# A change to a kernel

A Trainium2 kernel in Tile for eight cores. Each change is traced through the code before it is run; then its result is given, and at the end why.

## The inputs

From the reference program:

~~~python
D_MODEL = 1024
BATCH = 1
SEQ = 512
DEPTH = 2
N_MIXERS = 2
D_FF = 2816
CONV_WIDTH = 3
MLSTM_HEADS = 4
MLSTM_QK_DIM = D_MODEL // 2 // MLSTM_HEADS
MLSTM_V_DIM = D_MODEL // MLSTM_HEADS
MLSTM_CHUNK = 64
MLSTM_IN_DIM = 2 * MLSTM_HEADS * MLSTM_QK_DIM + 2 * MLSTM_HEADS * MLSTM_V_DIM + 2 * MLSTM_HEADS
NORM_EPS = 1e-6
kernel_name = "hybrid_shortconv_mlstm_macaron"
_drawn_inputs = setup_float32
def setup_float32(seed: int = 0) -> dict:
    key = jax.random.key(0)
    ks = jax.random.split(key, 20)
    D, F = D_MODEL, D_FF
    n_conv = (DEPTH + 1) // 2
    n_ml = DEPTH // 2
    nrm = lambda k, shape, scale: jax.random.normal(k, shape, jnp.float32) * scale
    forget_bias = jnp.linspace(3.0, 6.0, MLSTM_HEADS, dtype=jnp.float32)
    b_gates = jnp.concatenate([
        nrm(ks[10], (n_ml, MLSTM_HEADS), 0.1),
        forget_bias[None, :] + nrm(ks[11], (n_ml, MLSTM_HEADS), 0.1)], axis=-1)
    return {
        "x": nrm(ks[0], (BATCH, SEQ, D), 1.0),
        "norm_g": 1.0 + nrm(ks[1], (DEPTH, 3, D), 0.02),
        "ffn_w_gate": nrm(ks[2], (DEPTH, 2, D, F), D ** -0.5),
        "ffn_w_up": nrm(ks[3], (DEPTH, 2, D, F), D ** -0.5),
        "ffn_w_down": nrm(ks[4], (DEPTH, 2, F, D), F ** -0.5),
        "conv_w_in": nrm(ks[5], (n_conv, D, 3 * D), D ** -0.5),
        "conv_w": nrm(ks[6], (n_conv, CONV_WIDTH, D), CONV_WIDTH ** -0.5),
        "conv_w_out": nrm(ks[7], (n_conv, D, D), D ** -0.5),
        "mlstm_w_in": nrm(ks[8], (n_ml, D, MLSTM_IN_DIM), D ** -0.5),
        "mlstm_b_gates": b_gates,
        "mlstm_head_norm": 1.0 + nrm(ks[12], (n_ml, MLSTM_HEADS, MLSTM_V_DIM), 0.02),
        "mlstm_w_out": nrm(ks[9], (n_ml, D, D), D ** -0.5),
        "final_norm_g": 1.0 + nrm(ks[13], (D,), 0.02),
    }
def setup_float32(seed=0):
    import zlib
    import numpy as np
    out = dict(_drawn_inputs(seed))
    spreads = {}
    factors = {}
    for name, (base, spread) in spreads.items():
        noise = np.random.default_rng([zlib.crc32(name.encode()), seed]).standard_normal(out[name].shape)
        drawn = base * np.exp(spread * noise) if base else spread * noise
        out[name] = __import__('jax').numpy.asarray(drawn.astype(out[name].dtype))
    for name, factor in factors.items():
        out[name] = (out[name] * factor).astype(out[name].dtype)
    return out
def setup_inputs():
    return {k: jnp.asarray(v).astype(jnp.bfloat16) for k, v in setup_float32(0).items()}
~~~

## The kernel

This version passes the check below. Lines that stand in the diff are not repeated here, as marked.

~~~python
import concourse.bass as bass
from concourse import mybir
from concourse.masks import make_identity
BF = mybir.dt.bfloat16
F32 = mybir.dt.float32
# ... lines 6 to 12 stand in the diff
    return {
        "ffn_w_gate": (None, None, None, s8),
        "ffn_w_up": (None, None, None, s8),
        "ffn_w_down": (None, None, s8, None),
        "conv_w": (None, None, s8),
        "conv_w_out": (None, s8, None),
        "mlstm_head_norm": (None, ("core_a", "core_b"), "hbm"),
        "mlstm_w_out": (None, s8, None),
    }
def kernel(tc, ins, outs):
    from contextlib import ExitStack
# ... lines 24 to 35 stand in the diff
    pid_v = nc.vector.partition_id()
    def sync_dep(inst, on, why):
        tc.add_manual_dep(
            inst.ins,
            on.ins.name,
            mybir.DependencyInfo(mybir.DependencyClass.Sync, mybir.DependencyReason.DATA),
# ... lines 42 to 49 stand in the diff
    nc.scalar.dma_start(out=prm[48:56, :], in_=ins["final_norm_g"].rearrange("(k p) -> k p", p=128))
    nc.scalar.dma_start(out=prm[56:59, :], in_=ins["conv_w"][0])
    nc.scalar.dma_start(out=prm[59:60, :], in_=ins["mlstm_head_norm"][0])
    bgall = const.tile([128, 8], BF, name="bgall")
    nc.scalar.dma_start(out=bgall[:], in_=ins["mlstm_b_gates"][0:1, :].to_broadcast([128, 8]))
# ... lines 55 to 62 stand in the diff
        us = ins["ffn_w_up"][l, j].rearrange("(k p) f -> p k f", p=128)
        ds = ins["ffn_w_down"][l, j]
# ... lines 65 to 72 stand in the diff
    def conv_weights():
        w = wpool.tile([128, 3, 8, 128], BF, name="wci")
        wo = wpool.tile([128, 1024], BF, name="wco")
        W["ci"], W["co"] = w, wo
        src = ins["conv_w_in"][0].rearrange("(k p) f -> p k f", p=128)
        res = []
        for c in (1, 2, 0):
            res.append(lambda c=c: nc.sync.dma_start(out=w[:, c], in_=src[:, :, bass.ds(pid_sp * 128 + c * 1024, 128)]))
        res.append(lambda: nc.sync.dma_start(out=wo[:], in_=ins["conv_w_out"][0]))
        return res
    def mlstm_weights():
        wq = wpool.tile([128, 8, 128], BF, name="wq")
        wk = wpool.tile([128, 8, 128], BF, name="wk")
        wv = wpool.tile([128, 8, 258], BF, name="wv")
        wo = wpool.tile([128, 8, 128], BF, name="wo")
        wout = wpool.tile([128, 1024], BF, name="wmo")
        gall = wpool.tile([128, 8, 8], BF, name="gall")
        W.update(mq=wq, mk=wk, mv=wv, mo=wo, mout=wout)
        src = ins["mlstm_w_in"][0].rearrange("(k p) f -> p k f", p=128)
        head = pid_sp // 2
        other = pid_sp + 1 - (pid_sp % 2) * 2
        head_v = pid_v // 2
        def gates():
            i = nc.sync.dma_start(out=gall[:], in_=src[:, :, 3072:3080])
            nc.vector.tensor_copy(out=wv[:, :, 256:257], in_=gall[:, :, bass.ds(head_v, 1)])
            nc.vector.tensor_copy(out=wv[:, :, 257:258], in_=gall[:, :, bass.ds(head_v + 4, 1)])
            return i
        return [
            gates,
            lambda: nc.sync.dma_start(out=wv[:, :, 0:128], in_=src[:, :, bass.ds(pid_sp * 128 + 1024, 128)]),
            lambda: nc.sync.dma_start(out=wv[:, :, 128:256], in_=src[:, :, bass.ds(other * 128 + 1024, 128)]),
            lambda: nc.sync.dma_start(out=wq[:], in_=src[:, :, bass.ds(head * 128, 128)]),
            lambda: nc.sync.dma_start(out=wk[:], in_=src[:, :, bass.ds(head * 128 + 512, 128)]),
# ... lines 106 to 123 stand in the diff
    ident = const.tile([128, 128], BF, name="ident")
    make_identity(nc, ident[:])
    identf = const.tile([128, 128], F32, name="identf")
    make_identity(nc, identf[:])
    ones = const.tile([128, 128], BF, name="ones")
    nc.vector.memset(ones[:], 1.0)
    tri = const.tile([128, 128], F32, name="tri")
    nc.gpsimd.memset(tri[:], 1.0)
    nc.gpsimd.affine_select(out=tri[:], in_=tri[:], compare_op=ALU.is_ge, fill=0.0, base=0, pattern=[[1, 128]], channel_multiplier=-1)
# ... lines 133 to 140 stand in the diff
    nc.vector.tensor_copy(out=bg[:, 1:2], in_=bgall[:, bass.ds(hv + 4, 1)])
    gps = psm.tile([128, 64], BF, name="gps", tag="sm")
# ... lines 143 to 411 stand in the diff
~~~

## The check

Each version is built for the chip and then run in the instruction-level simulator with its race detector on. The run must end, and the outputs must be finite and agree with the reference within bounds. A version can fail by a data race, a semaphore race, a deadlock, NaN or inf, wrong values, a read of memory that it has not written, or a refusal by the build. The simulator fills memory that was never written with NaN and refuses most reads of bytes that still belong to an earlier tile. Tile gives a tile its slot at its first write; tiles of one tag take their slots in the order in which the code first writes them, while other ready work may be reordered; a deadlock over slots is found when the kernel is built.

## Change 1, to the kernel above

~~~diff
--- before.py
+++ after.py
@@ -6,7 +6,10 @@
 ACT = mybir.ActivationFunctionType
 ALU = mybir.AluOpType
 AX = mybir.AxisListType
-BLOCKS = [(0, 256), (256, 256)]
+NB = 4
+T = 128
+TS = 16
+I32 = mybir.dt.int32
 EPS = 1e-6
 def input_shard_spec():
     s8 = ("core_a", "core_b", "hbm")
@@ -24,12 +27,10 @@
     with ExitStack() as st:
         _body(st, tc, tc.nc, ins, outs[0])
 def _body(st, tc, nc, ins, out):
-    NB = len(BLOCKS)
-    FT = [(0, 128), (128, 128), (256, 96)]
     const = st.enter_context(tc.sbuf_pool(name="const", bufs=1))
     wpool = st.enter_context(tc.sbuf_pool(name="wts", bufs=1))
     xch = st.enter_context(tc.sbuf_pool(name="xch", bufs=1))
-    work = st.enter_context(tc.sbuf_pool(name="work", bufs=2))
+    work = st.enter_context(tc.sbuf_pool(name="work", bufs=3))
     psum = st.enter_context(tc.psum_pool(name="psum", bufs=6))
     psm = st.enter_context(tc.psum_pool(name="psm", bufs=2))
     pid_sp = nc.sync.partition_id()
@@ -42,8 +43,9 @@
             reason=why,
         )
     x_sb = const.tile([128, 4, 1024], BF, name="x_sb")
-    for j in range(4):
+    def load_x(j):
         nc.sync.dma_start(out=x_sb[:, j, :], in_=ins["x"][0, j * 128 : (j + 1) * 128, :])
+    load_x(0)
     prm = const.tile([64, 128], BF, name="prm")
     nc.vector.memset(prm[:], 0.0)
     nc.scalar.dma_start(out=prm[0:48, :], in_=ins["norm_g"].rearrange("l j (k p) -> (l j k) p", p=128))
@@ -55,8 +57,10 @@
     W = {}
     chunks = []
     def ffn_weights(l, j):
-        g = wpool.tile([128, 8, 352], BF, name=f"wg{l}{j}")
-        u = wpool.tile([128, 8, 352], BF, name=f"wu{l}{j}")
+        g = wpool.tile([128, 8, 384], BF, name=f"wg{l}{j}")
+        u = wpool.tile([128, 8, 384], BF, name=f"wu{l}{j}")
+        nc.gpsimd.memset(g[:, :, 352:384], 0.0)
+        nc.gpsimd.memset(u[:, :, 352:384], 0.0)
         d = wpool.tile([128, 3, 1024], BF, name=f"wd{l}{j}")
         W["g", l, j], W["u", l, j], W["d", l, j] = g, u, d
         gs = ins["ffn_w_gate"][l, j].rearrange("(k p) f -> p k f", p=128)
@@ -65,8 +69,10 @@
         res = []
         for h in range(2):
             k = slice(4 * h, 4 * h + 4)
-            res.append(lambda k=k: nc.sync.dma_start(out=g[:, k, :], in_=gs[:, k, :]))
-            res.append(lambda k=k: nc.sync.dma_start(out=u[:, k, :], in_=us[:, k, :]))
+            res.append(lambda k=k: nc.sync.dma_start(out=g[:, k, 0:352], in_=gs[:, k, :]))
+        for h in range(2):
+            k = slice(4 * h, 4 * h + 4)
+            res.append(lambda k=k: nc.sync.dma_start(out=u[:, k, 0:352], in_=us[:, k, :]))
         res.append(lambda: nc.sync.dma_start(out=d[:, 0:2, :], in_=ds[0:256].rearrange("(m p) f -> p m f", p=128)))
         res.append(lambda: nc.sync.dma_start(out=d[0:96, 2, :], in_=ds[256:352]))
         return res
@@ -106,18 +112,23 @@
             lambda: nc.sync.dma_start(out=wo[:], in_=src[:, :, bass.ds(pid_sp * 128 + 2048, 128)]),
             lambda: nc.sync.dma_start(out=wout[:], in_=ins["mlstm_w_out"][0]),
         ]
-    for c in ffn_weights(0, 0):
+    first = ffn_weights(0, 0)
+    for c in first[:4]:
         c()
-    xo = []
-    for b, (t0, T) in enumerate(BLOCKS):
-        ts = T // 8
-        t = const.tile([ts, 1024], BF, name=f"xo{b}")
-        nc.sync.dma_start(out=t[:], in_=ins["x"][0, bass.ds(pid_sp * ts + t0, ts), :])
-        xo.append(t)
+    load_x(1)
+    for c in first[4:]:
+        c()
+    load_x(2)
+    load_x(3)
+    xo = const.tile([NB * TS, 1024], BF, name="xo")
+    nc.sync.dma_start(
+        out=xo[:].rearrange("(b r t) d -> b r t d", b=NB, r=1),
+        in_=ins["x"][0].rearrange("(b r t) d -> b r t d", b=NB, r=8)[:, bass.ds(pid_sp, 1), :, :],
+    )
     for c in conv_weights():
         c()
     chunks += ffn_weights(0, 1) + ffn_weights(1, 0) + mlstm_weights() + ffn_weights(1, 1)
-    def feed(trigger, n=2):
+    def feed(trigger, n=1):
         for _ in range(n):
             if chunks:
                 sync_dep(chunks.pop(0)(), trigger, "weights behind the exchange")
@@ -133,8 +144,6 @@
     big = const.tile([128, 128], F32, name="big")
     nc.gpsimd.memset(big[:], 0.0)
     nc.gpsimd.affine_select(out=big[:], in_=big[:], compare_op=ALU.is_ge, fill=1e30, base=0, pattern=[[1, 128]], channel_multiplier=-1)
-    mhalf = const.tile([128, 512], F32, name="mhalf")
-    nc.gpsimd.memset(mhalf[:], -0.5)
     bg = const.tile([128, 2], F32, name="bg")
     hv = pid_v // 2
     nc.vector.tensor_copy(out=bg[:, 0:1], in_=bgall[:, bass.ds(hv, 1)])
@@ -143,269 +152,260 @@
     nc.tensor.transpose(gps[:], prm[:], ident[0:64, 0:64])
     gT = const.tile([128, 64], F32, name="gT")
     nc.vector.tensor_copy(out=gT[:], in_=gps[:])
-    rs_dst = [xch.tile([128, 8, T], BF, name=f"rsd{b}") for b, (_, T) in enumerate(BLOCKS)]
-    ag_dst = [xch.tile([128, 8, T], BF, name=f"agd{b}") for b, (_, T) in enumerate(BLOCKS)]
-    x0 = ag_dst
-    hres = [const.tile([128, T], F32, name=f"hres{b}") for b, (_, T) in enumerate(BLOCKS)]
-    ss0 = const.tile([128, 4], F32, name="ss0")
-    r0 = const.tile([128, 4], F32, name="r0")
-    for j in range(4):
+    rs_dst = [xch.tile([128, 8, 8 * TS], BF, name=f"rsd{b}") for b in range(NB)]
+    ag_dst = [xch.tile([128, 8, 8 * TS], BF, name=f"agd{b}") for b in range(NB)]
+    hres = const.tile([128, NB, 8 * TS], F32, name="hres")
+    def rsqrt(src, scale, w, tag):
+        x = work.tile([128, w], F32, name="qx", tag=tag + "x")
+        xh = work.tile([128, w], F32, name="qh", tag=tag + "h")
+        y = work.tile([128, w], F32, name="qy", tag=tag + "y")
+        a = work.tile([128, w], F32, name="qa", tag=tag + "a")
+        v = nc.vector
+        v.tensor_scalar(out=x[:], in0=src, scalar1=scale, scalar2=EPS, op0=ALU.mult, op1=ALU.add)
+        v.tensor_scalar(out=xh[:], in0=x[:], scalar1=-0.5, scalar2=None, op0=ALU.mult)
+        v.tensor_scalar(out=a[:].bitcast(I32), in0=x[:].bitcast(I32), scalar1=1, scalar2=None, op0=ALU.logical_shift_right)
+        v.tensor_scalar(out=y[:].bitcast(I32), in0=a[:].bitcast(I32), scalar1=-1.0, scalar2=float(0x5F3759DF), op0=ALU.mult, op1=ALU.add)
+        for _ in range(2):
+            v.tensor_tensor(out=a[:], in0=y[:], in1=y[:], op=ALU.mult)
+            v.tensor_tensor(out=a[:], in0=a[:], in1=xh[:], op=ALU.mult)
+            v.scalar_tensor_tensor(out=y[:], in0=a[:], scalar=1.5, in1=y[:], op0=ALU.add, op1=ALU.mult)
+        return y
+    def first_norm(j):
+        ss = work.tile([128, 1], F32, name="ss0", tag="ss0")
         junk = work.tile([128, 1024], BF, name="junk", tag="junk")
-        nc.scalar.activation(out=junk[:], in_=x_sb[:, j, :], func=ACT.Square, accum_out=ss0[:, j : j + 1])
-        nc.vector.tensor_scalar(out=r0[:, j : j + 1], in0=ss0[:, j : j + 1], scalar1=1.0 / 1024, scalar2=EPS, op0=ALU.mult, op1=ALU.add)
-        nc.gpsimd.tensor_tensor(out=r0[:, j : j + 1], in0=r0[:, j : j + 1], in1=mhalf[:, 0:1], op=ALU.pow)
-        nc.vector.tensor_scalar(out=x_sb[:, j, :], in0=x_sb[:, j, :], scalar1=r0[:, j : j + 1], scalar2=None, op0=ALU.mult)
-        b = next(i for i, (t0, T) in enumerate(BLOCKS) if t0 <= j * 128 < t0 + T)
-        t0, T = BLOCKS[b]
-        ts = T // 8
-        R0, nR = (j * 128 - t0) // ts, 128 // ts
-        xv = x0[b][:].rearrange("p r (k t) -> p r k t", t=ts)
+        nc.scalar.activation(out=junk[:], in_=x_sb[:, j, :], func=ACT.Square, accum_out=ss[:])
+        r = rsqrt(ss[:], 1.0 / 1024, 1, "n0")
+        xn = work.tile([128, 1024], BF, name="xn", tag="junk")
+        nc.vector.tensor_scalar(out=xn[:], in0=x_sb[:, j, :], scalar1=r[:], scalar2=None, op0=ALU.mult)
+        xv = ag_dst[j][:].rearrange("p r (k t) -> p k r t", t=TS)
+        for h in range(2):
+            tp = psum.tile([128, 4, 128], BF, name="tp", tag="acc")
+            for q in range(4):
+                k = 4 * h + q
+                nc.tensor.transpose(tp[:, q, :], xn[:, k * 128 : (k + 1) * 128], ident[:])
+            for q in range(4):
+                k = 4 * h + q
+                o = xv[:, k, :, :]
+                i = tp[:, q, :].rearrange("p (r t) -> p r t", t=TS)
+                if q % 2:
+                    nc.scalar.activation(out=o, in_=i, func=ACT.Copy, scale=gT[:, k : k + 1])
+                else:
+                    nc.vector.tensor_scalar(out=o, in0=i, scalar1=gT[:, k : k + 1], scalar2=None, op0=ALU.mult)
+    def first_residual():
+        hp = psm.tile([128, 8, NB, TS], BF, name="hp", tag="sm")
         for k in range(8):
-            tp = psum.tile([128, 128], BF, name="tp", tag="acc")
-            nc.tensor.transpose(tp[:], x_sb[:, j, k * 128 : (k + 1) * 128], ident[:])
-            o = xv[:, R0 : R0 + nR, k, :]
-            i = tp[:].rearrange("p (r t) -> p r t", t=ts)
-            if k % 2:
-                nc.scalar.activation(out=o, in_=i, func=ACT.Copy, scale=gT[:, k : k + 1])
-            else:
-                nc.vector.tensor_scalar(out=o, in0=i, scalar1=gT[:, k : k + 1], scalar2=None, op0=ALU.mult)
-    for b, (t0, T) in enumerate(BLOCKS):
-        ts = T // 8
-        hp = psm.tile([128, T], BF, name="hp", tag="sm")
+            nc.tensor.transpose(hp[:, k].rearrange("p b t -> p (b t)"), xo[:, k * 128 : (k + 1) * 128], ident[0 : NB * TS, 0 : NB * TS])
+        nc.vector.tensor_copy(out=hres[:].rearrange("p b (k t) -> p k b t", k=8), in_=hp[:])
+    def project(ps, w, src):
         for k in range(8):
-            nc.tensor.transpose(hp[:, k * ts : (k + 1) * ts], xo[b][:, k * 128 : (k + 1) * 128], ident[0:ts, 0:ts])
-        nc.vector.tensor_copy(out=hres[b][:], in_=hp[:])
-    def xT(src, b, k):
-        ts = BLOCKS[b][1] // 8
-        return src[:, :, k * ts : (k + 1) * ts]
-    def project(ps, w, src, b):
-        for k in range(8):
-            nc.tensor.matmul(ps, lhsT=w(k), rhs=xT(src, b, k), start=(k == 0), stop=(k == 7))
-    def project_out(b, lhs, rhs, nm):
-        T = BLOCKS[b][1]
-        ts = T // 8
-        send = work.tile([128, 8, 8, ts], BF, name="send", tag="send")
-        for kk in range(4):
-            ps = psum.tile([128, 2, T], F32, name="po", tag="acc")
-            for q in range(2):
-                k = kk * 2 + q
+            nc.tensor.matmul(ps, lhsT=w(k), rhs=src[:, :, k * TS : (k + 1) * TS], start=(k == 0), stop=(k == 7))
+    def project_out(lhs, rhs, nm):
+        send = work.tile([128, 8, 8, TS], BF, name="send", tag="send")
+        for h in range(2):
+            ps = psum.tile([128, 4, T], F32, name="po", tag="acc")
+            for q in range(4):
+                k = 4 * h + q
                 for m in range(nm):
                     nc.tensor.matmul(ps[:, q, :], lhsT=lhs(m, k), rhs=rhs(m), start=(m == 0), stop=(m == nm - 1))
-            for q in range(2):
-                k = kk * 2 + q
-                o = send[:, :, k, :]
-                i = ps[:, q, :].rearrange("p (s t) -> p s t", s=8)
-                if q == 0:
-                    nc.scalar.copy(out=o, in_=i)
-                else:
-                    nc.vector.tensor_copy(out=o, in_=i)
+            o = send[:, :, 4 * h : 4 * h + 4, :]
+            i = ps[:].rearrange("p k (s t) -> p s k t", s=8)
+            if h == 0:
+                nc.scalar.copy(out=o, in_=i)
+            else:
+                nc.vector.tensor_copy(out=o, in_=i)
         return send
     def ffn(l, j):
-        g, u, d = W["g", l, j], W["u", l, j], W["d", l, j]
-        def run(src, b):
-            T = BLOCKS[b][1]
+        def run(b):
+            g, u, d = W["g", l, j], W["u", l, j], W["d", l, j]
+            src = ag_dst[b]
+            fs = lambda m: slice(m * 128, (m + 1) * 128)
+            rows = (128, 128, 96)
+            pg = psum.tile([128, 3, T], F32, name="pg", tag="acc")
+            pu = psum.tile([128, 3, T], F32, name="pu", tag="acc")
+            for m in range(3):
+                project(pg[:, m, :], lambda k: g[:, k, fs(m)], src)
+            sg = work.tile([128, 3, T], F32, name="sg", tag="sg")
+            nc.scalar.activation(out=sg[:], in_=pg[:], func=ACT.Silu)
+            for m in range(3):
+                project(pu[:, m, :], lambda k: u[:, k, fs(m)], src)
             hT = work.tile([128, 3, T], BF, name="hT", tag="hT")
-            for m, (f0, fn) in enumerate(FT):
-                ps = psum.tile([128, 2, T], F32, name="gu", tag="acc")
-                project(ps[:fn, 0, :], lambda k: g[:, k, f0 : f0 + fn], src, b)
-                project(ps[:fn, 1, :], lambda k: u[:, k, f0 : f0 + fn], src, b)
-                sg = work.tile([128, T], F32, name="sg", tag="sg")
-                nc.scalar.activation(out=sg[:fn], in_=ps[:fn, 0, :], func=ACT.Silu)
-                nc.vector.scalar_tensor_tensor(out=hT[:fn, m, :], in0=sg[:fn], scalar=0.5, in1=ps[:fn, 1, :], op0=ALU.mult, op1=ALU.mult)
-            return project_out(b, lambda m, k: d[: FT[m][1], m, k * 128 : (k + 1) * 128], lambda m: hT[: FT[m][1], m, :], 3)
+            nc.vector.scalar_tensor_tensor(out=hT[:], in0=sg[:], scalar=0.5, in1=pu[:], op0=ALU.mult, op1=ALU.mult)
+            yield
+            yield project_out(lambda m, k: d[: rows[m], m, k * 128 : (k + 1) * 128], lambda m: hT[: rows[m], m, :], 3)
         return run
     u_all = const.tile([128, 514], F32, name="u_all")
     nc.vector.memset(u_all[:, 0:2], 0.0)
-    def conv(src, b):
-        t0, T = BLOCKS[b]
+    def conv(b):
+        t0 = b * T
+        src = ag_dst[b]
         w, wo = W["ci"], W["co"]
-        pch = psum.tile([128, 2, T], F32, name="pch", tag="acc")
-        pb = psum.tile([128, T], F32, name="pb", tag="acc")
-        project(pch[:, 0, :], lambda k: w[:, 1, k, :], src, b)
-        project(pch[:, 1, :], lambda k: w[:, 2, k, :], src, b)
-        project(pb[:], lambda k: w[:, 0, k, :], src, b)
+        pc = psum.tile([128, 3, T], F32, name="pc", tag="acc")
+        for q in (1, 2, 0):
+            project(pc[:, q, :], lambda k: w[:, q, k, :], src)
         c = work.tile([128, T], F32, name="cc", tag="cc")
-        nc.scalar.copy(out=c[:], in_=pch[:, 0, :])
+        nc.scalar.copy(out=c[:], in_=pc[:, 1, :])
         u = lambda s: u_all[:, 2 + t0 - s : 2 + t0 - s + T]
-        nc.vector.tensor_tensor(out=u(0), in0=c[:], in1=pch[:, 1, :], op=ALU.mult)
+        nc.vector.tensor_tensor(out=u(0), in0=c[:], in1=pc[:, 2, :], op=ALU.mult)
         acc = work.tile([128, T], F32, name="cacc", tag="cacc")
         nc.vector.tensor_scalar(out=acc[:], in0=u(0), scalar1=gT[:, 58:59], scalar2=None, op0=ALU.mult)
         nc.vector.scalar_tensor_tensor(out=acc[:], in0=u(1), scalar=gT[:, 57:58], in1=acc[:], op0=ALU.mult, op1=ALU.add)
         nc.vector.scalar_tensor_tensor(out=acc[:], in0=u(2), scalar=gT[:, 56:57], in1=acc[:], op0=ALU.mult, op1=ALU.add)
         y = work.tile([128, T], BF, name="cy", tag="cy")
-        nc.vector.tensor_tensor(out=y[:], in0=acc[:], in1=pb[:], op=ALU.mult)
-        return project_out(b, lambda m, k: wo[:, k * 128 : (k + 1) * 128], lambda m: y[:], 1)
+        nc.vector.tensor_tensor(out=y[:], in0=acc[:], in1=pc[:, 0, :], op=ALU.mult)
+        yield
+        yield project_out(lambda m, k: wo[:, k * 128 : (k + 1) * 128], lambda m: y[:], 1)
     kT = const.tile([128, 512], BF, name="kT")
     vN = const.tile([128, 4, 256], BF, name="vN")
     acol = const.tile([128, 4], F32, name="acol")
     Mx = const.tile([128, 512], F32, name="Mx")
     Fb = const.tile([128, 512], F32, name="Fb")
-    def mlstm(src, b):
-        t0, T = BLOCKS[b]
-        ts = T // 8
-        nj = T // 128
-        j0 = t0 // 128
-        gt = work.tile([128, nj, 2], F32, name="gt", tag="gt")
-        for j in range(nj):
-            pv = psum.tile([128, 258], F32, name="pv", tag="acc")
-            nR = 128 // ts
-            xc = work.tile([128, 8, 128], BF, name="xc", tag="xc")
-            nc.vector.tensor_copy(
-                out=xc[:].rearrange("p k (r t) -> p k r t", t=ts),
-                in_=src[:, j * nR : (j + 1) * nR, :].rearrange("p r (k t) -> p k r t", t=ts),
-            )
-            for k in range(8):
-                nc.tensor.matmul(pv[:], lhsT=xc[:, k, :], rhs=W["mv"][:, k, :], start=(k == 0), stop=(k == 7))
-            nc.vector.tensor_tensor(out=gt[:, j, :], in0=pv[:, 256:258], in1=bg[:], op=ALU.add)
-            nc.scalar.copy(out=vN[:, j0 + j, :], in_=pv[:, 0:256])
-        e = work.tile([128, nj], F32, name="ge", tag="ge")
-        lf = work.tile([128, nj], F32, name="lf", tag="lf")
-        nc.vector.scalar_tensor_tensor(out=e[:], in0=gt[:, :, 1], scalar=-1.0, in1=gt[:, :, 1], op0=ALU.mult, op1=ALU.min)
+    def mlstm(c):
+        src = ag_dst[c]
+        blk = slice(c * T, (c + 1) * T)
+        xc = work.tile([128, 8, 128], BF, name="xc", tag="xc")
+        nc.vector.tensor_copy(
+            out=xc[:].rearrange("p k (r t) -> p k r t", t=TS),
+            in_=src[:].rearrange("p r (k t) -> p k r t", t=TS),
+        )
+        pq = psum.tile([128, 3, T], F32, name="pq", tag="acc")
+        project(pq[:, 0, :], lambda k: W["mq"][:, k, :], src)
+        pv = psum.tile([128, 258], F32, name="pv", tag="acc")
+        for k in range(8):
+            nc.tensor.matmul(pv[:], lhsT=xc[:, k, :], rhs=W["mv"][:, k, :], start=(k == 0), stop=(k == 7))
+        gt = work.tile([128, 2], F32, name="gt", tag="gt")
+        nc.vector.tensor_tensor(out=gt[:], in0=pv[:, 256:258], in1=bg[:], op=ALU.add)
+        e = work.tile([128, 1], F32, name="ge", tag="ge")
+        lf = work.tile([128, 1], F32, name="lf", tag="lf")
+        nc.vector.scalar_tensor_tensor(out=e[:], in0=gt[:, 1:2], scalar=-1.0, in1=gt[:, 1:2], op0=ALU.mult, op1=ALU.min)
         nc.scalar.activation(out=e[:], in_=e[:], func=ACT.Exp)
         nc.scalar.activation(out=e[:], in_=e[:], func=ACT.Ln, bias=1.0)
-        nc.vector.scalar_tensor_tensor(out=lf[:], in0=gt[:, :, 1], scalar=0.0, in1=e[:], op0=ALU.min, op1=ALU.subtract)
-        pq = psum.tile([128, 2, T], F32, name="pq", tag="acc")
-        project(pq[:, 0, :], lambda k: W["mq"][:, k, :], src, b)
-        project(pq[:, 1, :], lambda k: W["mk"][:, k, :], src, b)
-        for j in range(nj):
-            c = j0 + j
-            bc = work.tile([128, 2, 128], F32, name="bc", tag="bc")
-            nc.vector.tensor_copy(out=bc[:, 0, :], in_=gt[:, j, 0:1].to_broadcast([128, 128]))
-            nc.vector.tensor_copy(out=bc[:, 1, :], in_=lf[:, j : j + 1].to_broadcast([128, 128]))
-            pg = psm.tile([128, 257], F32, name="pg", tag="sm")
-            nc.tensor.matmul(pg[:, 0:128], lhsT=bc[:, 0, :], rhs=identf[:], start=True, stop=True)
-            nc.tensor.matmul(pg[:, 128:256], lhsT=bc[:, 1, :], rhs=tri[:], start=True, stop=True)
-            nc.tensor.matmul(pg[:, 256:257], lhsT=tri[:], rhs=lf[:, j : j + 1], start=True, stop=True)
-            tsl = slice(c * 128, (c + 1) * 128)
-            carry = 0.0 if c == 0 else Fb[:, c * 128 - 1 : c * 128]
-            nc.vector.tensor_scalar(out=Fb[:, tsl], in0=pg[:, 128:256], scalar1=carry, scalar2=None, op0=ALU.add)
-            ab = work.tile([128, 128], F32, name="ab", tag="ab")
-            nc.vector.tensor_tensor(out=ab[:], in0=pg[:, 0:128], in1=Fb[:, tsl], op=ALU.subtract)
-            m0 = 0.0 if c == 0 else Mx[:, c * 128 - 1 : c * 128]
-            nc.vector.tensor_tensor_scan(out=Mx[:, tsl], data0=ab[:], data1=ab[:], initial=m0, op0=ALU.max, op1=ALU.max)
-            nc.vector.tensor_scalar(out=acol[:, c : c + 1], in0=pg[:, 256:257], scalar1=carry, scalar2=-1.0, op0=ALU.add, op1=ALU.mult)
-            nc.vector.tensor_tensor(out=acol[:, c : c + 1], in0=acol[:, c : c + 1], in1=gt[:, j, 0:1], op=ALU.add)
-        blk = slice(t0, t0 + T)
+        nc.vector.scalar_tensor_tensor(out=lf[:], in0=gt[:, 1:2], scalar=0.0, in1=e[:], op0=ALU.min, op1=ALU.subtract)
+        nc.scalar.copy(out=vN[:, c, :], in_=pv[:, 0:256])
+        project(pq[:, 1, :], lambda k: W["mk"][:, k, :], src)
+        project(pq[:, 2, :], lambda k: W["mo"][:, k, :], src)
+        bc = work.tile([128, 2, 128], F32, name="bc", tag="bc")
+        nc.vector.tensor_copy(out=bc[:, 0, :], in_=gt[:, 0:1].to_broadcast([128, 128]))
+        nc.vector.tensor_copy(out=bc[:, 1, :], in_=lf[:].to_broadcast([128, 128]))
+        pg = psm.tile([128, 257], F32, name="pgt", tag="sm")
+        nc.tensor.matmul(pg[:, 0:128], lhsT=bc[:, 0, :], rhs=identf[:], start=True, stop=True)
+        nc.tensor.matmul(pg[:, 128:256], lhsT=bc[:, 1, :], rhs=tri[:], start=True, stop=True)
+        nc.tensor.matmul(pg[:, 256:257], lhsT=tri[:], rhs=lf[:], start=True, stop=True)
+        carry = 0.0 if c == 0 else Fb[:, c * 128 - 1 : c * 128]
+        nc.vector.tensor_scalar(out=Fb[:, blk], in0=pg[:, 128:256], scalar1=carry, scalar2=None, op0=ALU.add)
+        ab = work.tile([128, 128], F32, name="ab", tag="ab")
+        nc.vector.tensor_tensor(out=ab[:], in0=pg[:, 0:128], in1=Fb[:, blk], op=ALU.subtract)
+        m0 = 0.0 if c == 0 else Mx[:, c * 128 - 1 : c * 128]
+        nc.vector.tensor_tensor_scan(out=Mx[:, blk], data0=ab[:], data1=ab[:], initial=m0, op0=ALU.max, op1=ALU.max)
+        nc.vector.tensor_scalar(out=acol[:, c : c + 1], in0=pg[:, 256:257], scalar1=carry, scalar2=-1.0, op0=ALU.add, op1=ALU.mult)
+        nc.vector.tensor_tensor(out=acol[:, c : c + 1], in0=acol[:, c : c + 1], in1=gt[:, 0:1], op=ALU.add)
+        w = work.tile([128, 4, T], F32, name="w", tag="w")
+        nc.vector.tensor_tensor(out=w[:, c, :], in0=Mx[:, blk], in1=big[:], op=ALU.add)
+        for i in range(c + 1):
+            nc.scalar.activation(out=w[:, i, :], in_=w[:, c, :] if i == c else Mx[:, blk], func=ACT.Exp, scale=-1.0, bias=acol[:, i : i + 1])
+        qT = work.tile([128, T], BF, name="qT", tag="qT")
+        nc.scalar.copy(out=qT[:], in_=pq[:, 0, :])
+        nc.vector.tensor_scalar(out=kT[:, blk], in0=pq[:, 1, :], scalar1=128.0**-0.5, scalar2=None, op0=ALU.mult)
+        so = work.tile([128, T], F32, name="so", tag="so")
+        nc.scalar.activation(out=so[:], in_=pq[:, 2, :], func=ACT.Exp, scale=-1.0)
         em = work.tile([128, T], F32, name="em", tag="em")
         nc.vector.tensor_tensor(out=em[:], in0=Fb[:, blk], in1=Mx[:, blk], op=ALU.add)
         nc.scalar.activation(out=em[:], in_=em[:], func=ACT.Exp, scale=-1.0)
-        qT = work.tile([128, T], BF, name="qT", tag="qT")
-        nc.scalar.copy(out=qT[:], in_=pq[:, 0, :])
-        nc.vector.tensor_scalar(out=kT[:, blk], in0=pq[:, 1, :], scalar1=128.0**-0.5, scalar2=None, op0=ALU.mult)
-        po = psum.tile([128, T], F32, name="pog", tag="acc")
-        project(po[:], lambda k: W["mo"][:, k, :], src, b)
-        so = work.tile([128, T], F32, name="so", tag="so")
-        nc.scalar.activation(out=so[:], in_=po[:], func=ACT.Exp, scale=-1.0)
+        P = work.tile([128, 4, T], BF, name="P", tag="P")
+        pS = psum.tile([128, 4, T], F32, name="pS", tag="acc")
+        for i in range(c + 1):
+            nc.tensor.matmul(pS[:, i, :], lhsT=kT[:, i * 128 : (i + 1) * 128], rhs=qT[:], start=True, stop=True)
+        nc.vector.tensor_tensor(out=P[:, : c + 1, :], in0=w[:, : c + 1, :], in1=pS[:, : c + 1, :], op=ALU.mult)
+        pn = psum.tile([128, 3, T], F32, name="pn", tag="acc")
+        for q, l in ((2, lambda i: ones[:]), (0, lambda i: vN[:, i, 0:128]), (1, lambda i: vN[:, i, 128:256])):
+            for i in range(c + 1):
+                nc.tensor.matmul(pn[:, q, :], lhsT=l(i), rhs=P[:, i, :], start=(i == 0), stop=(i == c))
         nc.vector.tensor_scalar(out=so[:], in0=so[:], scalar1=1.0, scalar2=None, op0=ALU.add)
         nc.vector.reciprocal(out=so[:], in_=so[:])
-        ns = j0 + nj
-        P = work.tile([128, ns, T], BF, name="P", tag=f"P{b}")
-        pn = psum.tile([128, 2, T], F32, name="pn", tag="acc")
-        pd = psum.tile([128, T], F32, name="pd", tag="acc")
-        for i in range(ns):
-            lo = max(0, i * 128 - t0)
-            n = T - lo
-            pS = psum.tile([128, T], F32, name="pS", tag="acc")
-            nc.tensor.matmul(pS[:, lo:], lhsT=kT[:, i * 128 : (i + 1) * 128], rhs=qT[:, lo:], start=True, stop=True)
-            w = work.tile([128, T], F32, name="w", tag="w")
-            if i >= j0:
-                nc.vector.tensor_tensor(out=w[:, lo : lo + 128], in0=Mx[:, t0 + lo : t0 + lo + 128], in1=big[:], op=ALU.add)
-                nc.scalar.activation(out=w[:, lo : lo + 128], in_=w[:, lo : lo + 128], func=ACT.Exp, scale=-1.0, bias=acol[:, i : i + 1])
-                r = lo + 128
-            else:
-                r = 0
-            if r < T:
-                nc.scalar.activation(out=w[:, r:], in_=Mx[:, t0 + r : t0 + T], func=ACT.Exp, scale=-1.0, bias=acol[:, i : i + 1])
-            nc.vector.tensor_tensor(out=P[:, i, lo:], in0=w[:, lo:], in1=pS[:, lo:], op=ALU.mult)
-        for (dst, l) in ((pd[:], lambda i: ones[:]), (pn[:, 0, :], lambda i: vN[:, i, 0:128]), (pn[:, 1, :], lambda i: vN[:, i, 128:256])):
-            for i in range(ns):
-                lo = max(0, i * 128 - t0)
-                nc.tensor.matmul(dst[:, lo:], lhsT=l(i), rhs=P[:, i, lo:], start=(i == 0), stop=(i == ns - 1))
         r = work.tile([128, T], F32, name="rden", tag="rden")
-        nc.scalar.activation(out=r[:], in_=pd[:], func=ACT.Abs)
+        nc.scalar.activation(out=r[:], in_=pn[:, 2, :], func=ACT.Abs)
         nc.vector.tensor_tensor(out=r[:], in0=r[:], in1=em[:], op=ALU.max)
         nc.vector.reciprocal(out=r[:], in_=r[:])
         h = work.tile([128, 2, T], F32, name="hh", tag="hh")
+        nc.vector.tensor_tensor(out=h[:], in0=pn[:, 0:2, :], in1=r[:].unsqueeze(1).to_broadcast([128, 2, T]), op=ALU.mult)
         sq = work.tile([128, 2, T], BF, name="hsq", tag="hsq")
-        for q in range(2):
-            nc.vector.tensor_tensor(out=h[:, q, :], in0=r[:], in1=pn[:, q, :], op=ALU.mult)
-            nc.scalar.activation(out=sq[:, q, :], in_=h[:, q, :], func=ACT.Square)
-        pss = psum.tile([128, T], F32, name="pss", tag="acc")
+        nc.scalar.activation(out=sq[:], in_=h[:], func=ACT.Square)
+        pss = psm.tile([128, T], F32, name="pssh", tag="sm")
         for q in range(2):
             nc.tensor.matmul(pss[:], lhsT=ones[:], rhs=sq[:, q, :], start=(q == 0), stop=(q == 1))
         rs = work.tile([128, T], F32, name="rsh", tag="rsh")
         nc.vector.tensor_scalar(out=rs[:], in0=pss[:], scalar1=1.0 / 256, scalar2=EPS, op0=ALU.mult, op1=ALU.add)
-        nc.gpsimd.tensor_tensor(out=rs[:], in0=rs[:], in1=mhalf[:, :T], op=ALU.pow)
+        nc.scalar.activation(out=rs[:], in_=rs[:], func=ACT.Ln)
+        nc.scalar.activation(out=rs[:], in_=rs[:], func=ACT.Exp, scale=-0.5)
         nc.vector.tensor_tensor(out=rs[:], in0=rs[:], in1=so[:], op=ALU.mult)
         z = work.tile([128, T], BF, name="z", tag="z")
         nc.vector.scalar_tensor_tensor(out=z[:], in0=h[:, 0, :], scalar=gT[:, 59:60], in1=rs[:], op0=ALU.mult, op1=ALU.mult)
-        return project_out(b, lambda m, k: W["mout"][:, k * 128 : (k + 1) * 128], lambda m: z[:], 1)
+        yield
+        yield project_out(lambda m, k: W["mout"][:, k * 128 : (k + 1) * 128], lambda m: z[:], 1)
     stages = [ffn(0, 0), conv, ffn(0, 1), ffn(1, 0), mlstm, ffn(1, 1)]
     NS = len(stages)
-    def after(b, s, rsd):
-        T = BLOCKS[b][1]
-        ts = T // 8
-        sm = work.tile([128, T], F32, name="rsum", tag=f"rsum{b}")
-        nc.vector.tensor_reduce(out=sm[:], in_=rsd[:].rearrange("p r e -> p e r"), axis=AX.X, op=ALU.add)
-        nc.vector.tensor_tensor(out=hres[b][:], in0=hres[b][:], in1=sm[:], op=ALU.add)
-        sq = work.tile([128, T], BF, name="sq", tag=f"sq{b}")
-        nc.scalar.activation(out=sq[:], in_=hres[b][:], func=ACT.Square)
-        pss = psm.tile([128, ts], F32, name="pss", tag="sm")
+    kt = lambda ap: ap.rearrange("p (k t) -> p k t", k=8)
+    def post(s, b, cc, sem):
+        hb = hres[:, b, :]
+        pr = psm.tile([128, 8 * TS], F32, name="pr", tag="sm")
+        for r in range(8):
+            nc.tensor.matmul(pr[:], lhsT=ident[:], rhs=rs_dst[b][:, r, :], start=(r == 0), stop=(r == 7))
+        nc.vector.tensor_tensor(out=hb, in0=hb, in1=pr[:], op=ALU.add)
+        sq = work.tile([128, 8 * TS], BF, name="sq", tag="sq")
+        nc.scalar.activation(out=sq[:], in_=hb, func=ACT.Square)
+        hg = work.tile([128, 8 * TS], F32, name="hg", tag="hg")
+        gi = (s + 1) * 8
+        nc.vector.tensor_tensor(out=kt(hg[:]), in0=kt(hb), in1=gT[:, gi : gi + 8].unsqueeze(2).to_broadcast([128, 8, TS]), op=ALU.mult)
+        yield
+        pss = psm.tile([128, TS], F32, name="pss", tag="sm")
         for k in range(8):
-            nc.tensor.matmul(pss[:], lhsT=ones[:], rhs=sq[:, k * ts : (k + 1) * ts], start=(k == 0), stop=(k == 7))
-        rs = work.tile([128, ts], F32, name="rs", tag=f"rs{b}")
-        nc.vector.tensor_scalar(out=rs[:], in0=pss[:], scalar1=1.0 / 1024, scalar2=EPS, op0=ALU.mult, op1=ALU.add)
-        nc.gpsimd.tensor_tensor(out=rs[:], in0=rs[:], in1=mhalf[:, :ts], op=ALU.pow)
-        hg = work.tile([128, T], F32, name="hg", tag=f"hg{b}")
-        gi = (s + 1) * 8
-        nc.vector.tensor_tensor(
-            out=hg[:].rearrange("p (k t) -> p k t", k=8),
-            in0=hres[b][:].rearrange("p (k t) -> p k t", k=8),
-            in1=gT[:, gi : gi + 8].unsqueeze(2).to_broadcast([128, 8, ts]),
-            op=ALU.mult,
-        )
-        y = work.tile([128, T], BF, name="y", tag=f"y{b}")
-        nc.vector.tensor_tensor(
-            out=y[:].rearrange("p (k t) -> p k t", k=8),
-            in0=hg[:].rearrange("p (k t) -> p k t", k=8),
-            in1=rs[:].unsqueeze(1).to_broadcast([128, 8, ts]),
-            op=ALU.mult,
-        )
-        return y
+            nc.tensor.matmul(pss[:], lhsT=ones[:], rhs=sq[:, k * TS : (k + 1) * TS], start=(k == 0), stop=(k == 7))
+        rs = rsqrt(pss[:], 1.0 / 1024, TS, "nn")
+        y = work.tile([128, 8 * TS], BF, name="y", tag="y")
+        nc.vector.tensor_tensor(out=kt(y[:]), in0=kt(hg[:]), in1=rs[:].unsqueeze(1).to_broadcast([128, 8, TS]), op=ALU.mult)
+        nxt = ag_dst[b]
+        k = next(sem)
+        if s < NS - 1:
+            n = cc.remote_dma_broadcast_einops(nxt[:], y[:], remote_sem=k, repeat="R p f -> S p R f")
+            feed(cc.last_trigger)
+            cc.wait_inc(k, n, acquire=[nxt[:]])
+        else:
+            yo = work.tile([128, 128], BF, name="yo", tag="yo")
+            pf = psm.tile([128, 128], BF, name="pf", tag="sm")
+            nc.tensor.transpose(pf[:], y[:], ident[:])
+            nc.vector.tensor_copy(out=yo[:], in_=pf[:])
+            n = cc.remote_dma_broadcast_einops(nxt[:], yo[:], remote_sem=k, repeat="R p f -> S p R f")
+            cc.wait_inc(k, n, acquire=[nxt[:]])
+            for q in range(8):
+                nc.sync.dma_start(
+                    out=out[0, b * T : (b + 1) * T, q * 128 : (q + 1) * 128].rearrange("(r p) f -> p r f", r=8),
+                    in_=nxt[q * TS : (q + 1) * TS, :, :],
+                )
+        yield
     bufs = [t[:] for t in rs_dst + ag_dst]
     with tc.collective(replica_groups=[list(range(8))], shared_outs=bufs, sems=2 * NS * NB) as cc:
         sem = iter(cc.sems)
-        cur = list(x0)
-        for s, run in enumerate(stages):
-            for b, (t0, T) in enumerate(BLOCKS):
-                ts = T // 8
-                send = run(cur[b], b)
-                dst = rs_dst[b]
+        waiting = []
+        for j in range(NB):
+            first_norm(j)
+        first_residual()
+        for s in range(NS):
+            lag = 2 if s in (1, 4) else 1
+            for b in range(NB):
+                g = stages[s](b)
+                next(g)
+                early = []
+                while len(waiting) >= lag:
+                    p = waiting.pop(0)
+                    next(p)
+                    early.append(p)
+                send = next(g)
                 k = next(sem)
-                n = cc.remote_dma_broadcast_einops(dst[:], send[:].rearrange("p s k t -> p s (k t)"), remote_sem=k, rearrange="R p S f -> S p R f")
+                n = cc.remote_dma_broadcast_einops(rs_dst[b][:], send[:].rearrange("p s k t -> p s (k t)"), remote_sem=k, rearrange="R p S f -> S p R f")
                 feed(cc.last_trigger)
-                cc.wait_inc(k, n, acquire=[dst[:]])
-                y = after(b, s, dst)
-                k = next(sem)
-                if s < NS - 1:
-                    nxt = ag_dst[b]
-                    n = cc.remote_dma_broadcast_einops(nxt[:], y[:], remote_sem=k, repeat="R p f -> S p R f")
-                    feed(cc.last_trigger)
-                    cc.wait_inc(k, n, acquire=[nxt[:]])
-                    cur[b] = nxt
-                else:
-                    W4 = 1024 * ts // 128
-                    pf = psm.tile([128, W4], BF, name="pf", tag="sm")
-                    for q in range(8):
-                        p0, c0 = (q * 128 // W4) * ts, q * 128 % W4
-                        nc.tensor.transpose(pf[p0 : p0 + ts, c0 : c0 + 128], y[:, q * ts : (q + 1) * ts], ident[:])
-                    yo = work.tile([128, W4], BF, name="yo", tag=f"yo{b}")
-                    nc.vector.tensor_copy(out=yo[:], in_=pf[:])
-                    nxt = ag_dst[b]
-                    n = cc.remote_dma_broadcast_einops(nxt[:], yo[:], remote_sem=k, repeat="R p f -> S p R f")
-                    cc.wait_inc(k, n, acquire=[nxt[:]])
-                    for q in range(128 // ts):
-                        nc.sync.dma_start(
-                            out=out[0, t0 : t0 + T, q * W4 : (q + 1) * W4].rearrange("(r p) f -> p r f", r=8),
-                            in_=nxt[q * ts : (q + 1) * ts, :, :],
-                        )
+                cc.wait_inc(k, n, acquire=[rs_dst[b][:]])
+                for p in early:
+                    next(p)
+                waiting.append(post(s, b, cc, sem))
+        for p in waiting:
+            next(p)
+            next(p)
~~~

### Trace

1. Hunks in order.
- Header: `NB = 4`, `T = 128`, `TS = 16`, and `I32`.
- `work` goes from 2 to 3 buffers.
- `load_x` splits the x load.
- Gate and up weights widen from 352 to 384 columns, with zero memsets.
- Load order changes, and `xo` becomes one tile filled by one DMA.
- `feed` goes to `n=1`, and `mhalf` leaves.
- Exchange tiles become four per direction, and `hres` becomes one tile.
- `rsqrt` is a new Vector bit trick.
- `first_norm` and `first_residual` move inside the collective.
- The stages become generators, `post` replaces `after`, and there are 48 semaphores.

2. SBUF in bytes per partition.
- Weights: four FFN sets of 3 x 6144 = 73,728, conv 8192 and mLSTM 12,448, so 94,368.
- Exchange: 8 x 2048 = 16,384.
- Work tags: about 20.2 KB x 3, near 60.7 KB.
- Constants: near 25 KB.
- Total: about 196 KB against about 208 KiB, so some 16 KB remain.

PSUM is 6 + 2 slots. The largest tiles, `[128, 4, T]` F32, are exactly 2048 bytes, so eight banks suffice.

3. Padding. Could columns 352 to 383 bring NaN into `pg[:, 2, :]`? `nc.gpsimd.memset(g[:, :, 352:384], 0.0)` and its twin for `u` write them, and the DMAs write `0:352`. Rows 96 to 127 of `hT[:, 2]` become silu(0) times 0. The down projection reads `d[: rows[m], m, ...]`, 96 rows for m=2, so the unloaded `d[96:128, 2]` is never read.

4. Weights under `feed(n=1)`. Chunks number 6 + 6 + 7 + 6 = 25. Stage 0 issues four reduce triggers and three gather triggers, making 7. Stage 1 makes 8, 10, 12, 14. Stage 2, which needs 6, makes 17, 19, 21, 23. Stage 3 needs 12, and stage 3 itself reaches 25. mLSTM needs 19 and the last FFN 25. Every weight write is therefore coded before its first read.

5. Generator schedule. Does any stage read `ag_dst[b]` before its gather is issued?
- Stage 0: b=1 completes post(0,0), b=2 post(0,1), b=3 post(0,2). `waiting` holds post(0,3).
- Stage 1, lag 2: b=0 pops nothing; b=1 completes post(0,3); b=2 post(1,0); b=3 post(1,1). Block 3 is projected at b=3, after post(0,3).
- Stage 2, lag 1: b=0 reads block 0, done, then pops both post(1,2) and post(1,3). Blocks 2 and 3 are read later.
- Stage 3 follows with lag 1, and stages 4 and 5 repeat the pattern of 1 and 2. The end drains post(5,3) with two `next` calls.

Semaphore draws are 24 reduces plus 24 gathers, equal to `2 * NS * NB` = 48, in the same order on each core.

6. Buffer reuse across cores. May a peer overwrite `rs_dst[b]` while the eight identity matmuls read it? A peer's next send for b needs the gather of b from all cores. This core's `y` depends on `hb`, which depends on `pr`, so the reads come first. May a gather overwrite `ag_dst[b]` under projections? A peer's gather needs this core's `send`, which follows the projections, `xc` included. The same chain covers `first_norm`'s writes inside the collective.

7. Slot deadlock. Two posts open at once (stage 2, b=0) hold two `sq` and two `hg`, within three slots. Their `pr` tiles are released by the add before `pss` needs a slot. mLSTM writes `pq`, `pv`, `pS`, `pn` in "acc", four of six, then two `po`. `pgt` and `pssh` are each consumed inside the first half of mLSTM. `xn` shares tag "junk" in code order.

8. PSUM groups. `pg`, `pu`, `pc`, `pq`, `pn`, `po` put several groups in one bank. The Trainium skill's PSUM page says a starting matmul clears bits, not data, over the bank, so open groups would be broken. Each group here runs to its stop before the next starts; `pq[:, 0]` finishes before `pq[:, 1]`. Finished values persist.

9. `rsqrt`. `a` = bits >> 1, then `-1.0 * a + float(0x5F3759DF)` in fp32. Values near 2^30 round by at most 64 integer steps, about 2^-17 relative in the seed. Two Newton trips with `xh = -0.5x` give y(1.5 - 0.5xy²), about 5e-6. The shift and the arithmetic are in separate instructions. The integer immediate `scalar1=1` must reach the engine as raw 1; as 1.0's bits the shift would saturate. It is written as a Python int on int32 operands, which fits the raw form, though the encoder is not visible.

10. `xo` load. The destination `xo[:].rearrange("(b r t) d -> b r t d", b=NB, r=1)` has later dim t stepping whole partitions. The Trainium skill's DMA page warns that such an SBUF pattern builds but mis-addresses, taking partitions from dim 0 alone. Taken literally, partitions 0, 16, 32 and 48 would each receive 16 x 2048 bytes past the row. Yet the steps are 16 rows and 1 row with counts 4 and 16, so b and t merge exactly into one dim of 64 partitions, unlike a `p k f` reordering. Whether lowering merges them is not printed; flat addressing also lands right. This stays open as a risk. The source takes rows b*128 + pid*16 + t, which match partition b*16 + t.

11. Residual and output layout. `hp[:, k]` is 64 contiguous BF elements, and the copy goes to `p k b t` of `hres`, column k*16+t. `pr`'s columns have that same order from `send` `k t`. At the end `yo` partition q*16+t holds feature block q; the store reads `nxt[q*TS:(q+1)*TS]` into rows r*16+t. These agree. Final norm index (5+1)*8 = 48 matches `prm[48:56]`.

12. mLSTM at c=0 and c=3. At c=0, `carry` and `m0` are 0.0 and one `w` slice is used. At c=3, `w[:, 3]` receives the mask sum, slices 0 to 2 read `Mx`, and slice 3 is rewritten in place. Only `P[:, :c+1]` is written and read. Each Vector product has at most one PSUM input. `Ln` then `Exp` at scale -0.5 gives the inverse root the removed power gave.

13. Weighing. No certain fault emerges. The riskiest new access is the split-partition `xo` destination, whose two partition dims form one unbroken 64-row run; next is the integer shift. The forecast is a pass, with wrong values as the main alternative.

Verdict before the run: it passes the check (chance of passing: 73 in 100).

### Result

The version read memory that it had not written, or went out of bounds.

~~~text
concourse.bass_interp.WorkerFailure: Worker process crashed during simulation: 1 (exit code 1), 2 (exit code 1), 3 (exit code 1), 4 (exit code 1), 5 (exit code 1), 6 (exit code 1), 7 (exit code 1), 8 (exit code 1)
Worker 1 raised ValueError: xo_140: access pattern [[16384, 4], [1, 16384]] at element offset 0, with 2-byte elements, spans bytes [0, 32768) of each partition, counted from the tensor's first byte there, but the tensor's bytes there are [0, 2048). On trn2 a run past the end does not wrap into the next partition: it lands on whatever is allocated after the tensor in the same one. Keep the access inside the tensor, or allocate one tensor that covers the whole range
(The other workers' errors are in this exception's `raised`, and on stderr.)
~~~

## Trying a fix

Step 10 found this fault and left it open. `[[16384, 4], [1, 16384]]` is its view as lowered: four partitions, each a run of 16 rows x 1024 elements, 32768 bytes against the 2048 of `xo`. A repair must keep partitions in dim 0, so one DMA per block.

~~~diff
--- before.py
+++ after.py
@@ -122,8 +122,6 @@
     load_x(3)
     xo = const.tile([NB * TS, 1024], BF, name="xo")
-    nc.sync.dma_start(
-        out=xo[:].rearrange("(b r t) d -> b r t d", b=NB, r=1),
-        in_=ins["x"][0].rearrange("(b r t) d -> b r t d", b=NB, r=8)[:, bass.ds(pid_sp, 1), :, :],
-    )
+    for b in range(NB):
+        nc.sync.dma_start(out=xo[b * TS : (b + 1) * TS, :], in_=ins["x"][0, bass.ds(pid_sp * TS + b * T, TS), :])
     for c in conv_weights():
         c()
~~~

Each DMA writes 16 whole partitions of 1024 elements, so no run leaves a row, and the four slices fill all 64 partitions that `first_residual` transposes. Rows b*128 + pid*16 + t still meet partition b*16 + t. The tile keeps its size; only three DMAs are added. The main risk is a fault that this one hid: the integer shift and the mixed integer and float arithmetic of `rsqrt`, or an ordering in the new pipeline. A pass is still the likelier end. Chance of passing: 77 in 100.

The patched version passed the check.

The pass confirms that four loads into whole 16-partition slices of `xo` satisfy the check, and it did not bear out the forecast's worry about `rsqrt` or the pipeline ordering; the patched version was not run on a chip. The patch cures the fault. It gives up only the single-DMA form of the load, and no other printed SBUF-side DMA view splits the partition axis. No run tested the other hunks alone.

## Why change 1 failed

The deciding rule is in the Trainium skill's DMA page: an SBUF-side pattern takes its partitions from dim 0 alone, and later steps run inside that partition's row. The page exempts only a destination walked through a DGE shape register, and no printed line sets one up.

Before the change each block had its own tile, filled through `t[:]`, whose dim 0 stepped one row.

A chip would be harmed: by the page the data lands in unrelated SBUF bytes, and 60 of the 64 rows of `xo` are never loaded. Not run on a chip.

The trace in hindsight. Step 10 went wrong. It found the line, cited the rule and worked out the literal result, then let it go: "the steps are 16 rows and 1 row with counts 4 and 16, so b and t merge exactly into one dim of 64 partitions". That merge was assumed. The lowering merged t with d instead, which the numbers allowed just as well: t's step of 1024 elements equals d's length.

Even unmerged, t would be a later dim stepping whole partitions, which the cited page says mis-addresses. "Flat addressing also lands right" set against the rule the reading that the rule denies.

The count was also off: each of the four partitions receives 16 x 2048 bytes in all, of which 15 x 2048 = 30720 lie past the row. Step 13 then rested the pass on the "unbroken 64-row run". The patched version leaves dim 0 of each destination as 16 partitions one row apart, and it passed with the rest of the change in place.

To carry over. When a change gives a DMA an SBUF-side view that splits the partition axis over several dims, take partitions from dim 0 alone and compare the bytes of all later dims with the tensor's row, unless a printed line shows an exemption.
